# A change to a kernel

A Trainium2 kernel in Tile. Each change is traced through the code before it is run; then its result is given, and at the end why.

## The inputs

From the reference program:

~~~python
D_MODEL = 1024
BATCH = 1
SEQ = 2048
DEPTH = 1
DEC_BATCH = 1
DEC_SEQ = 32
PAST_LEN = 512
CHUNK = 64
HEAD_DIM = 64
A_HEADS = 4
A_WIDTH = A_HEADS * HEAD_DIM
CONV_W = 4
LRU_C = 8.0
B_HEADS = 4
B_WIDTH = B_HEADS * HEAD_DIM
C_HEADS = 8
C_KV_HEADS = 2
C_GROUP = C_HEADS // C_KV_HEADS
C_WIDTH = C_HEADS * HEAD_DIM
C_KV_WIDTH = C_KV_HEADS * HEAD_DIM
WINDOW = 128
D_MIX = A_WIDTH + B_WIDTH + C_WIDTH
IN_SIZES = (A_WIDTH, A_WIDTH, B_WIDTH, B_WIDTH, B_WIDTH, B_WIDTH, C_WIDTH, C_KV_WIDTH, C_KV_WIDTH)
D_IN = sum(IN_SIZES)
D_FF = -(-8 * D_MODEL // (3 * 256)) * 256
ALPHA = (2.0 * DEPTH) ** 0.25
BETA = (8.0 * DEPTH) ** -0.25
LN_EPS = 1e-5
NEG = -1e30
kernel_name = 'hybrid_stream_rglru_retention_swa_step'
_first_inputs = setup_inputs
_narrow_inputs = setup_inputs
~~~

The reference program's inputs, by name, type and shape:

~~~text
x_prompt: float32 [1, 2048, 1024]
x_sample: float32 [1, 32, 1024]
state_conv: float32 [1, 1, 3, 256]
state_lru: float32 [1, 1, 256]
state_ret: float32 [1, 1, 4, 64, 64]
cache_k: float32 [1, 1, 128, 2, 64]
cache_v: float32 [1, 1, 128, 2, 64]
ln_in_g: float32 [1024]
ln_in_b: float32 [1024]
w_in: float32 [1, 1024, 2304]
conv_w: float32 [1, 4, 256]
conv_b: float32 [1, 256]
w_rg_a: float32 [1, 4, 64, 64]
b_rg_a: float32 [1, 256]
w_rg_x: float32 [1, 4, 64, 64]
b_rg_x: float32 [1, 256]
lru_lambda: float32 [1, 256]
ret_gn_g: float32 [1, 256]
ret_gn_b: float32 [1, 256]
sinks: float32 [1, 8]
w_out: float32 [1, 1024, 1024]
ln1_g: float32 [1, 1024]
ln1_b: float32 [1, 1024]
w_gate: float32 [1, 1024, 2816]
w_up: float32 [1, 1024, 2816]
w_down: float32 [1, 2816, 1024]
ln2_g: float32 [1, 1024]
ln2_b: float32 [1, 1024]
~~~

## The kernel

This version passes the check below. Parts that the changes do not touch are left out, as marked.

~~~python
from contextlib import ExitStack
import numpy as np
import concourse.bass as bass
import concourse.tile as tile
from concourse import mybir
from concourse._compat import with_exitstack
F32 = mybir.dt.float32
F32R = mybir.dt.float32r
AF = mybir.ActivationFunctionType
ALU = mybir.AluOpType
AXL = mybir.AxisListType
D = 1024
SEQ = 2048
DEC = 32
HD = 64
KT = D // 128
D_IN = 2304
D_FF = 2816
FT = D_FF // 128
WINDOW = 128
WARM = 5
ALPHA = float(np.float32(2.0 ** 0.25))
EPS = 1e-5
GELU_C = 0.7978845608028654
BLOCKS = (256, 384, 384, 384, 384, 256)
NBLK = len(BLOCKS)
START = tuple(int(x) for x in np.cumsum((0,) + BLOCKS[:-1])) + (256, 1152)
GROUPS = ((0, 22),)
GROUPS0 = ((0, 4), (4, 8), (8, 12), (12, 16), (16, 18), (18, 22))
NUNIT, NSTAGE = 3, 3
FIRST_SHARE, SHARE, LAST_SHARE = 1.4, 1.35, 1.0
GROUPSS = (((0, 3), (3, 6), (6, 9), (9, 12), (12, 15), (15, 17), (17, 19), (19, 22)),) * 2
AFTER = (1, 1)
HALF = 448
PART = 2 * HALF
NPART = 2
NPAIR = 7
NRAW = 6
SM = {}
# ... lines 40 to 45 left out
SM_W = _at
TB = {}
# ... lines 48 to 52 left out
TB_W = _at
def tables():
    t = np.zeros((128, TB_W), np.float64)
    def put(name, a):
        t[:a.shape[0], TB[name][0]:TB[name][1]] = a.reshape(a.shape[0], -1)
# ... lines 58 to 77 left out
def tile_hybrid_step(ctx: ExitStack, tc: tile.TileContext, io, outs):
    nc = tc.nc
    pe, act, dve, pool, sp = nc.tensor, nc.scalar, nc.vector, nc.gpsimd, nc.sync
    cst = ctx.enter_context(tc.tile_pool(name="cst", bufs=1))
    tk = ctx.enter_context(tc.tile_pool(name="tk", bufs=1))
    dr = ctx.enter_context(tc.tile_pool(name="dr", bufs=1, space=bass.MemoryType.DRAM))
    ctx.enter_context(tc.manual_schedule())
    pm = ctx.enter_context(tc.tile_pool(name="pm", bufs=1, space=bass.MemoryType.PSUM))
    lefts, rights = ctx.enter_context(ExitStack()), ctx.enter_context(ExitStack())
    fw = rights.enter_context(tc.tile_pool(name="fw", bufs=1, side="right"))
    fas = rights.enter_context(ExitStack())
    fa = fas.enter_context(tc.tile_pool(name="fa", bufs=1, side="right"))
    mx = lefts.enter_context(tc.tile_pool(name="mx", bufs=1))
    sb = lefts.enter_context(tc.tile_pool(name="sb", bufs=1))
    ps = lefts.enter_context(tc.tile_pool(name="ps", bufs=1, space=bass.MemoryType.PSUM))
    def mmbank():
        return pm.tile([128, 512], F32, name="mm", bufs=4)
    def sdbank():
        return ps.tile([128, 512], F32, name="sd", bufs=4)
    def ptok(b):
        return BLOCKS[b] if b < NBLK else PART
    def ncol(b):
        return ptok(b) + (DEC if b == 0 else 0)
    def ttiles(b):
        t = [(i * 128, 128) for i in range(ptok(b) // 128)]
        return t + ([(ptok(b), DEC)] if b == 0 else [])
    tok, arrived = {}, {}
    side, express, pace = {}, {}, {"rate": 1.5, "credit": 0.0, "turn": [], "twice": False, "factor": 1.0, "turns": 0}
    def row_tile():
        return tk.tile([128, D], F32, name="tok", bufs=11)
    def load_x(b, ts=(0, 1, 2)):
        for t, (c0, rows) in enumerate(ttiles(b)):
            if t not in ts:
                continue
            x = row_tile()
            if c0 < BLOCKS[b]:
                sp.dma_start(x, io["x"][START[b] + c0:START[b] + c0 + 128, :])
            else:
                sp.dma_start(x[:DEC, :], io["xs"])
            tok.setdefault(b, []).append(x)
        arrived[b] = pace["turns"] + 5
    rows1 = {}
    cols0 = dr.tile([128, KT, 256 + DEC], F32, name="cols0")
    cols1 = {(s, th, kh): dr.tile([128, 4, HALF], F32, name=f"cols{s}{th}{kh}")
             for s in range(NPART) for th in range(2) for kh in range(2)}
    def rows_of(b, t):
        key = (0, t) if b == 0 else START[b] // 128 + t
        if key not in rows1:
            rows1[key] = dr.tile([128, D], F32, name="rows" + "_".join(map(str, np.atleast_1d(key))))
        return rows1[key]
    def load_rows(b, ts):
        for t, (c0, rows) in enumerate(ttiles(b)):
            if t in ts:
                x = row_tile()
                sp.dma_start(x[:rows, :], rows_of(b, t)[:rows, :])
                tok.setdefault(b, []).append(x)
                arrived[b] = pace["turns"] + 5
    load_x(0, (0,))
    head = mx.tile([128, 144], F32, name="head")
    ident = head[:, :128]
    g_in, b_in = head[:, 128:136], head[:, 136:144]
    tb = mx.tile([128, TB_W], F32, name="tb")
    sm = mx.tile([128, SM_W], F32, name="sm")
    sp.dma_start(head, io["head"])
    mhalf = cst.tile([128, 4], F32, name="mhalf")
    pool.memset(mhalf, -0.5)
    warm = cst.tile([128, 1], F32, name="warm")
# ... lines 145 to 150 left out
    def T(n):
        return tb[:, TB[n][0]:TB[n][1]]
    def S(n):
        return sm[:, SM[n][0]:SM[n][1]]
# ... lines 155 to 165 left out
    def raw(u):
        return plan[u][0] in "OD" and plan[u][1] == 0
    kept = {}
    def keeps(u):
        kind, b, x = plan[u][:3]
        return kind in "WO" and b == 1 + (x % 2 == 0)
    def known(u):
        kind, b, x = plan[u][:3]
        return kind in "WO" and b > 1 + (x % 2 == 0)
    def unit_pair(u):
        pair = fw.tile([128, 2048], F32R, name="pair", bufs=NUNIT)
        whi[u], wlo[u] = pair[:, 0:1024], pair[:, 1024:2048]
        return pair
    def feed(i):
        while front["dma"] < min(len(plan), i + 6):
# ... lines 181 to 186 left out
            else:
# ... lines 188 to 190 left out
                staged[u] = fw.tile([128, 1024], F32, name="stage", bufs=NSTAGE)
                sp.dma_start(staged[u], plan[u][3])
            front["dma"] += 1
    def first_part(u, tile_=None):
        unit_pair(u)
        act.activation(whi[u], staged[u], AF.Copy)
        front["hi"] = u + 1
    def second_part(u, eng=dve):
        eng.tensor_tensor(wlo[u], staged[u], whi[u].bitcast(F32), op=ALU.subtract)
        pace["credit"] -= 1.25
        front["lo"] = u + 1
        if keeps(u):
            key = plan[u][0], plan[u][2]
            kept[key] = dr.tile([128, 2048], F32, name="kept%s%d" % key)
            for c, w in ((0, whi[u]), (1024, wlo[u])):
                later(lambda c=c, w=w: sp.dma_start(kept[key][:, c:c + 1024], w.bitcast(F32)))
    def split(i):
        while front["hi"] < min(front["dma"], i + NUNIT):
            first_part(front["hi"])
        while front["lo"] < min(front["hi"], i + 2):
            second_part(front["lo"])
    norming = []
    def start(name, gen, fast=0):
        side[name] = gen
        if fast:
            express[name] = fast
        else:
            pace["turn"].append(name)
    def advance(name):
        try:
            c = next(side[name])
            return 0.5 if c is None else c
        except StopIteration:
            del side[name]
            if not express.pop(name, 0):
                pace["turn"].remove(name)
            return 0.0
    def step():
        for name, n in list(express.items()):
            for _ in range(n):
                if name in side:
                    advance(name)
        pace["turns"] += 1
        pace["credit"] = min(pace["credit"], 1.0) + pace["rate"]
        for name in pace["turn"][:]:
            if pace["credit"] <= 0.0:
                break
            pace["turn"].remove(name)
            pace["turn"].append(name)
            pace["credit"] -= advance(name)
    def wait(turns):
        until = pace["turns"] + turns
        while pace["turns"] < until:
            yield 0.0
    def pipeline(gens, every):
        gens, active, n = list(gens), [], 0
        while gens or active:
            if gens and n % every == 0:
                active.append(gens.pop(0))
            cost = 0.0
            for g in active[:]:
                try:
                    c = next(g)
                    cost += 0.5 if c is None else c
                except StopIteration:
                    active.remove(g)
            n += 1
            yield cost
    def drain(*names):
        while any(n in side for n in names):
            before = len(side), norming[:]
            pace["turns"] += 1
            for n in names:
                if n in side:
                    advance(n)
            if norming and norming[0] not in names and (len(side), norming[:]) == before:
                advance(norming[0])
    late = []
    def later(fn):
        late.append(fn)
    def run_late():
        fs = late[:]
        late.clear()
        for f in fs:
            f()
    def bcast(name):
        t = row_tile()
        src = io[name]
        sp.dma_start(t, bass.AP(tensor=src.tensor, offset=src.offset, ap=[[0, 128], [1, D]]))
        return t
    def norm(name, b, g, be):
        while norming or len(tok.get(b, ())) < len(ttiles(b)) or pace["turns"] < arrived.get(b, 0):
            yield 0.0
        norming.append(name)
        n = len(ttiles(b))
        gt, bt = bcast(g), bcast(be)
        here = pace["turns"] + 4
        st = sb.tile([128, n, 2, 6], F32, name="ln_st", bufs=2)
        mv = sb.tile([128, n, 2], F32, name="ln_mv", bufs=2)
        rs = sb.tile([128, n], F32, name="ln_rs", bufs=2)
        def tile_(t, rows):
            x = tok[b][t][:rows, :]
            for i in range(2):
                dve.bn_stats(st[:rows, t, i, :], x[:, i * 512:(i + 1) * 512])
            dve.bn_aggr(mv[:rows, t, :], st[:rows, t])
            dve.tensor_scalar(rs[:rows, t:t + 1], mv[:rows, t, 1:2], EPS, None, op0=ALU.add)
            yield 1.75
            pool.tensor_tensor(rs[:rows, t:t + 1], rs[:rows, t:t + 1], mhalf[:rows, 0:1], op=ALU.pow)
            yield 0.1
            while pace["turns"] < here:
                yield 0.0
            dve.scalar_tensor_tensor(x, x, mv[:rows, t, 0:1], gt[:rows, :], op0=ALU.subtract, op1=ALU.mult)
            yield 1.35
            dve.scalar_tensor_tensor(x, x, rs[:rows, t:t + 1], bt[:rows, :], op0=ALU.mult, op1=ALU.add)
            yield 1.35
        yield from pipeline([tile_(t, rows) for t, (_, rows) in enumerate(ttiles(b))], 1)
        norming.clear()
    def gained(b):
        while norming:
            yield 0.0
        norming.append("g0")
        gt, bt = bcast("ln_in_g"), bcast("ln_in_b")
        yield from wait(4)
        for op, w in ((ALU.mult, gt), (ALU.add, bt)):
            for t, (_, rows) in enumerate(ttiles(b)):
                x = tok[b][t][:rows, :]
                dve.tensor_tensor(x, x, w[:rows, :], op=op)
                yield 1.2
        norming.clear()
    def to_features(b, hi, lo):
        def half(t, c0, rows, h):
            p = (mmbank if b == 1 and t == 2 else sdbank)().rearrange("p (f c) -> p f c", f=4)
            for f in range(4):
                ft = 4 * h + f
                pe.transpose(p[:, f, :rows], tok[b][t][:rows, ft * 128:(ft + 1) * 128], ident[:rows, :rows])
            dst = (slice(None), slice(4 * h, 4 * h + 4), slice(c0, c0 + rows))
            act.activation(hi[dst], p[:, :, :rows], AF.Copy)
            yield 0.1
            dve.tensor_tensor(lo[dst], p[:, :, :rows], hi.bitcast(F32)[dst], op=ALU.subtract)
            yield 0.7
        yield from pipeline([half(t, c0, rows, h) for t, (c0, rows) in enumerate(ttiles(b)) for h in range(2)], 1)
    def hl(b, tag, k=8, bufs=1):
        n = ncol(b)
        at = {"hO": sb, "hA": fa}.get(tag, fw)
        return (at.tile([128, k, n], F32R, name=tag + "h", bufs=bufs),
                at.tile([128, k, n], F32R, name=tag + "l", bufs=bufs))
    def to_memory(b):
        def half(t, c0, rows, h):
# ... lines 339 to 342 left out
            stg = sb.tile([128, 4, 128], F32, name="stg", bufs=3)
# ... lines 344 to 353 left out
            yield 0.1
        yield from pipeline([half(t, c0, rows, h) for t, (c0, rows) in enumerate(ttiles(b)) for h in range(2)], 2)
    hA, hOab, hOc, hB = {}, {}, {}, {}
    def ln0(b):
        yield from norm(f"n{b}", b, "ln_in_g", "ln_in_b")
    def h0(b):
        hA[b] = hl(b, "hA")
        yield from to_features(b, *hA[b])
    def ln1(b):
        yield from norm(f"m{b}", b, "ln1_g", "ln1_b")
        for t, (_, rows) in enumerate(ttiles(b)):
            sp.dma_start(rows_of(b, t)[:rows, :], tok[b][t][:rows, :])
        yield from wait(2)
        yield from to_memory(b)
        del tok[b]
        if b + 3 < NBLK:
            load_x(b + 3)
    def columns0():
        h, l = hB[0] = hl(0, "hA")
        n = ncol(0)
        for k0, k1 in ((0, 3), (3, 6), (6, 8)):
            w = row_tile()[:, :(k1 - k0) * n].rearrange("p (k c) -> p k c", c=n)
            sp.dma_start(w, cols0[:, k0:k1, :])
            yield from wait(4)
            for k in range(k0, k1):
                act.activation(h[:, k, :], w[:, k - k0, :], AF.Copy)
                dve.tensor_tensor(l[:, k, :], w[:, k - k0, :], h[:, k, :].bitcast(F32), op=ALU.subtract)
                yield 0.5
    def ln2(b):
        after = max(b, NBLK - 1) + 1
        ahead = 11 - 2 - len(ttiles(b))
        mine = tok[b]
        gt, bt = bcast("ln2_g"), bcast("ln2_b")
        here = pace["turns"] + 5
        n = len(ttiles(b))
        st = sb.tile([128, n, 2, 6], F32, name="ln_st", bufs=2)
        mv = sb.tile([128, n, 2], F32, name="ln_mv", bufs=2)
        rs = sb.tile([128, n], F32, name="ln_rs", bufs=2)
        more = list(range(len(ttiles(after)))) if after < NBLK + NPART else []
        for _ in range(min(ahead, len(more))):
            load_rows(after, (more.pop(0),))
        def tile_(t, c0, rows):
            x = mine[t][:rows, :]
            for i in range(2):
                dve.bn_stats(st[:rows, t, i, :], x[:, i * 512:(i + 1) * 512])
            dve.bn_aggr(mv[:rows, t, :], st[:rows, t])
            dve.tensor_scalar(rs[:rows, t:t + 1], mv[:rows, t, 1:2], EPS, None, op0=ALU.add)
            yield 1.75
            pool.tensor_tensor(rs[:rows, t:t + 1], rs[:rows, t:t + 1], mhalf[:rows, 0:1], op=ALU.pow)
            yield 0.1
            while pace["turns"] < here:
                yield 0.0
            dve.scalar_tensor_tensor(x, x, mv[:rows, t, 0:1], gt[:rows, :], op0=ALU.subtract, op1=ALU.mult)
            yield 1.35
            dve.scalar_tensor_tensor(x, x, rs[:rows, t:t + 1], bt[:rows, :], op0=ALU.mult, op1=ALU.add)
            yield 1.35
            if c0 < ptok(b):
                sp.dma_start(outs["y"][START[b] + c0:START[b] + c0 + 128, :], x)
            else:
                sp.dma_start(outs["ys"], x)
            mine[t] = None
            if more:
                load_rows(after, (more.pop(0),))
            yield 0.0
        yield from pipeline([tile_(t, c0, rows) for t, (c0, rows) in enumerate(ttiles(b))], 2)
        del gt, bt
        while more:
            load_rows(after, (more.pop(0),))
        del tok[b]
    kb = mx.tile([128, 512], F32, name="kb")
    ks = S("ck")
    axtail = mx.tile([128, 2, 3], F32, name="axtail")
    lru = mx.tile([128, 2], F32, name="lru")
    ret = mx.tile([128, 2, 128], F32, name="ret")
    ret_s = S("ret").rearrange("p (t e) -> p t e", t=2)
    lam = mx.tile([128, 8, 2], F32, name="lam")
    hb = mx.tile([128, 2, 2], F32, name="hb")
    SBUFS = {}
    for kv in range(2):
        SBUFS["e", kv] = mx.tile([128, 2, 193], F32, name=f"sbe{kv}")
        SBUFS["o", kv] = mx.tile([128, 2, 257], F32, name=f"sbo{kv}")
# ... lines 435 to 439 left out
    def prepare(b):
# ... lines 441 to 443 left out
        dve.tensor_scalar(mx, ab, 0.0, None, op0=ALU.max)
        dve.tensor_tensor(ab, ab, l, op=ALU.min)
        yield 0.4
        act.activation(y, ab, AF.Exp)
# ... lines 448 to 467 left out
    def out_ab(b):
        if b not in hOab:
            hOab[b] = hl(b, "hO", 4)
        return hOab[b]
    def parts_o(b, k):
        h, l = (hOab if k < 4 else hOc)[b]
        return h[:, k % 4, :], l[:, k % 4, :], oraw[b][:, k, :] if b in oraw else None
    def mix_a(b):
        P, N = ptok(b), ncol(b)
        L = P if N == P else P + 3 + DEC
        ax, ag = za[b]
        segs = [(0, 0, P)] if N == P else [(0, 0, P), (P + 3, P, DEC)]
        U = sb.tile([128, 2, L], F32, name="a_u")
        A = sb.tile([128, 2, L], F32, name="a_a")
        Q = ax
        def gated(i):
# ... lines 484 to 497 left out
            X = sb.tile([128, L], F32, name="a_x", bufs=2)
# ... lines 499 to 509 left out
            X = sb.tile([128, N], F32, name="a_x", bufs=2)
# ... lines 511 to 540 left out
        yield from pipeline([gated(i) for i in range(2)], 1)
        act.activation(Q[:, :, :L], Q[:, :, :L], AF.Sqrt, scale=0.25)
        yield 0.1
        yield from pipeline([scanned(i) for i in range(2)], 1)
        if b == NBLK - 1:
            sp.dma_start(outs["p_lru"], lru)
        if N > P:
            lru_s = sb.tile([128, 2], F32, name="lru_s")
            pool.tensor_copy(lru_s, Q[:, :, L - 1])
            sp.dma_start(outs["s_lru"], lru_s)
    def mix_b(b):
        P, N = ptok(b), ncol(b)
        z = zb[b]
        bv, bk, bq, bg = (z[:, 2 * i:2 * i + 2, :] for i in range(4))
        for i in range(2):
            X = sb.tile([128, N], F32, name="b_s")
# ... lines 557 to 561 left out
        def chunk(c0, n, state, gi):
            cs = slice(c0, c0 + n)
            vt = sb.tile([128, 2, 128], F32, name="b_v")
            kw = sb.tile([128, 4, 64], F32, name="b_k")
            sm_ = sb.tile([128, 4, 128], F32, name="b_s")
            qw = sb.tile([128, 2, 128], F32, name="b_q")
# ... lines 568 to 602 left out
            st = sb.tile([128, 4, 6], F32, name="b_st")
            mv = sb.tile([128, 4, 2], F32, name="b_mv")
            rs = sb.tile([128, 4], F32, name="b_rs")
# ... lines 606 to 613 left out
            on = sb.tile([128, 4, 64], F32, name="b_o")
# ... lines 615 to 644 left out
    def mix_c(b):
        P, N = ptok(b), ncol(b)
# ... lines 647 to 650 left out
        vt = vtok[b] = sb.tile([128, 3, 128], F32, name="c_v", bufs=2)
# ... lines 652 to 656 left out
        if N > P:
            vs = sb.tile([32, 128], F32, name="c_vs")
# ... lines 659 to 662 left out
            kst = sb.tile([32, 128], F32, name="c_kst")
            act.activation(kst, pk[:DEC, :128], AF.Copy)
            sp.dma_start(outs["s_k"], kst)
        if b == NBLK - 1:
# ... lines 667 to 669 left out
            kt = sb.tile([128, 128], F32, name="c_kst")
# ... lines 671 to 673 left out
        def part(dst, src):
            act.activation(oh[dst], src, AF.Copy)
            yield 0.1
            dve.tensor_tensor(ol[dst], src, oh.bitcast(F32)[dst], op=ALU.subtract)
            yield 0.4
        def chunk(c):
# ... lines 680 to 685 left out
            mx = sb.tile([128, 2, 2], F32, name="c_mx", bufs=3)
            den = sb.tile([128, 2, 2], F32, name="c_den", bufs=3)
# ... lines 688 to 717 left out
            for kv, s in enumerate(bufs):
                pp = sdbank().rearrange("p (k q) -> p k q", k=2)
                pt = sb.tile([128, 2, 256], F32, name="c_pt", bufs=2)
# ... lines 721 to 738 left out
        def sample():
            s = SBUFS["e", 0]
            mx = sb.tile([128, 2, 2], F32, name="c_mx", bufs=3)
            den = sb.tile([128, 2, 2], F32, name="c_den", bufs=3)
# ... lines 743 to 760 left out
            pt = sb.tile([128, 2, 2, 128], F32, name="c_pt", bufs=2)
# ... lines 762 to 774 left out
        yield from pipeline([chunk(c) for c in range(P // 64)] + ([sample()] if N > P else []), 3)
        pool.tensor_copy(kb[:, 0:128], kb[:, P:P + 128])
        yield
    def product(p, wh, wl, xh, xl):
        for x, (w, a) in enumerate(((wh, xh), (wl, xh), (wh, xl))):
            if x == 1 and pace["twice"]:
                step()
            for k in range(8):
                pe.matmul(p, w[:, k, :], a[:, k, :], start=(x == 0 and k == 0), stop=(x == 2 and k == 7))
    def w_unit(b, f, wh, wl):
        P, N = ptok(b), ncol(b)
# ... lines 786 to 790 left out
        if f == 0:
            drain(f"C{b - 1}")
            zc[b] = (sb.tile([128, P // 64, 4, 64], F32, name="zq"),
                     sb.tile([128, 4, DEC], F32, name="zqs") if N > P else None,
                     sb.tile([128, N], F32, name="zv"))
        if f == 10:
            drain(f"B{b - 1}")
            zb[b] = sb.tile([128, 8, N], F32, name="zb")
        if f == 6:
            drain(f"A{b - 1}")
            L = P if N == P else P + 3 + DEC
            za[b] = (sb.tile([128, 2, L + 3], F32, name="zax"), sb.tile([128, 2, N], F32, name="zag"))
# ... lines 803 to 825 left out
    def gu_unit(b, f, s, wh, wl):
        N = ncol(b)
# ... lines 828 to 833 left out
        if s == 0:
            t = gate_bank[f] = fw.tile([128, N], F32, name="g_t", bufs=2)
            act.activation(t, p[:, :N], AF.Tanh, scale=0.5)
            dve.scalar_tensor_tensor(t, t, 1.0, p[:, :N], op0=ALU.add, op1=ALU.mult)
        else:
# ... lines 839 to 846 left out
            if N > ptok(b):
                gs = fw.tile([128, DEC], F32, name="g_s", bufs=6)
# ... lines 849 to 853 left out
        tiles = ttiles(b)
# ... lines 855 to 874 left out
    def accumulate(b, key, half, fresh, only=None):
        for t, (c0, rows) in enumerate(ttiles(b)):
# ... lines 877 to 896 left out
    def whole_o(b):
        P, N = ptok(b), ncol(b)
        oraw[b] = sb.tile([128, 8, DEC], F32, name="oraw")
        for k, (oh, ol) in ((0, hOab[b]), (4, hOc[b])):
            dve.tensor_tensor(oraw[b][:, k:k + 4, :], oh[:, :, P:N].bitcast(F32), ol[:, :, P:N].bitcast(F32),
                              op=ALU.add)
    seq = []
    def q_w(b, f0, f1):
        for f in range(f0, f1):
            seq.append(("W", b, f, io["win"][f]))
    def q_o(b):
        for i in range(8):
            seq.append(("O", b, i, io["wout"][i]))
    def q_d(b, g):
        f0, f1 = GROUPS0[g]
        for half in range(2):
            for x in range((f1 - f0) // 2):
                seq.append(("D", b, (g, half, x), io["wdn"][half * (FT // 2) + f0 // 2 + x]))
    def q_gu(b, a0, a1):
        for f in range(a0, a1):
            seq.append(("G", b, (f, 0), io["wgu"][2 * f]))
            seq.append(("G", b, (f, 1), io["wgu"][2 * f + 1]))
            if f == FT - 1:
                finish("x0")
                do(lambda: first_weights())
            for g, (f0, f1) in enumerate(GROUPS0):
                if f == f1 - 1:
                    q_d(b, g)
    def do(fn):
        seq.append(("do", fn))
    def begin(name, gen, b, fast=0):
        do(lambda: start(f"{name}{b}", gen(b), fast))
    def finish(*names):
        do(lambda: drain(*names))
    def share(x):
        do(lambda: pace.update(factor=x, twice=True))
    def unit_time(kind, b):
        if kind in "WG":
            return 0.024 * (ncol(b) / 2.4 + 14)
        return 1.4 * (ptok(b) // 128) + (0.4 if b == 0 else 0.0)
    def mixers(b):
        return f"A{b}", f"B{b}", f"C{b}"
    def first():
# ... lines 940 to 942 left out
        tiles, N = ttiles(0), ncol(0)
        st = sb.tile([128, 3, 2, 6], F32, name="ln_st", bufs=2)
        mv = sb.tile([128, 3, 2], F32, name="ln_mv", bufs=2)
        rs = sb.tile([128, 3], F32, name="ln_rs", bufs=2)
        banks_ = [mmbank() for _ in range(4)] + [sdbank() for _ in range(4)]
        def applied(t):
            c0, rows = tiles[t]
            x = tok[0][t][:rows, :]
            lo_, hi_ = (slice(0, 512), slice(512, 1024)) if t == 2 else (slice(0, 0), slice(0, 1024))
            dve.scalar_tensor_tensor(mv[:rows, t, 1:2], mv[:rows, t, 0:1], -1.0, rs[:rows, t:t + 1],
                                     op0=ALU.mult, op1=ALU.mult)
            act.activation(x[:, hi_], x[:, hi_], AF.Identity, bias=mv[:rows, t, 1:2], scale=rs[:rows, t:t + 1])
            if t == 2:
                dve.tensor_scalar(x[:, lo_], x[:, lo_], rs[:rows, t:t + 1], mv[:rows, t, 1:2],
                                  op0=ALU.mult, op1=ALU.add)
            for k in range(8):
                pe.transpose(banks_[k][:, c0:c0 + rows], x[:, k * 128:(k + 1) * 128], ident[:rows, :rows])
        for t, (_, rows) in enumerate(tiles):
# ... lines 961 to 973 left out
        whole = sb.tile([128, 8, N], F32, name="zb")
# ... lines 975 to 1035 left out
    def run():
        plan.extend(s for s in seq if s[0] != "do")
        i = 0
        for s in seq:
            if s[0] == "do":
                s[1]()
                continue
            kind, b, x, _ = s
            pace["rate"] = pace["factor"] * unit_time(kind, b) / 2
            feed(i)
            split(i)
            feed(i)
            split(i)
            run_late()
            step()
            wh, wl = whi.pop(i), wlo.pop(i)
            if kind == "W":
                w_unit(b, x, wh, wl)
            elif kind == "G":
                gu_unit(b, *x, wh, wl)
            elif kind == "O":
                half, kp = divmod(x, 4)
                t_unit(b, ("O", half), [parts_o(b, k) for k in (2 * kp, 2 * kp + 1)], wh, wl, staged.get(i),
                       kp == 0, kp == 3)
                if kp == 3:
                    accumulate(b, ("O", half), half, True)
            else:
                g, half, kp = x
                f0, f1 = GROUPS0[g]
                end = f0 + 2 * kp + 2 == f1
                t_unit(b, ("D", half), [G[k] for k in (f0 + 2 * kp, f0 + 2 * kp + 1)], wh, wl, staged.get(i),
                       kp == 0, end)
                if end:
                    accumulate(b, ("D", half), half, g == 0)
            staged.pop(i, None)
            i += 1
        run_late()
        assert not side and not late, (list(side), late)
    xp = pg = wp = None
    def change():
        nonlocal xp, pg
        lefts.close()
        xp = lefts.enter_context(tc.tile_pool(name="xp", bufs=1))
        pg = lefts.enter_context(tc.tile_pool(name="pg", bufs=1, space=bass.MemoryType.PSUM))
        start("x0", columns_first())
    def first_weights():
        nonlocal wp
        fas.close()
        wp = lefts.enter_context(tc.tile_pool(name="wp", bufs=1))
        loads()
        start("w0", (need([(0, 0, n)]) and None for n in ("b11", "t1", "t2")))
    def gbank(n=HALF):
        return pg.tile([128, 512], F32, name="gu", bufs=4)[:, :n]
    def two():
        return xp.tile([128, 2, HALF], F32, name="two", bufs=4)
    X, GT, whole_x = {}, {}, {}
    def factor(n):
        at, c = (xp, 4) if n in ("a11", "s1", "s2", "a12") else (sb, 3)
        X[n] = at.tile([128, 4, HALF], F32R, name="xl", bufs=c), at.tile([128, 4, HALF], F32R, name="xh", bufs=c)
    def columns_first():
# ... lines 1096 to 1098 left out
        b, c, d = (xp.tile([128, 4, HALF], F32, name="g", bufs=3) for _ in range(3))
        for x, th, kh in ((b, 1, 0), (c, 1, 1), (d, 0, 1)):
            yield from wait(4)
            sp.dma_start(x, cols1[0, th, kh])
        whole_x.update(a22=c, s3=b, s4=d)
        for n in ("a11", "s2", "s1", "a12"):
            factor(n)
        yield from wait(5)
        for i in range(2):
            k = slice(2 * i, 2 * i + 2)
            e = two()
            def split(n, w):
                act.activation(X[n][1][:, k, :], w, AF.Copy)
                yield 0.1
                dve.tensor_tensor(X[n][0][:, k, :], w, X[n][1][:, k, :].bitcast(F32), op=ALU.subtract)
                yield 1.1
            dve.tensor_tensor(b[:, k, :], a[i], b[:, k, :], op=ALU.subtract)
            yield from split("a11", a[i])
            dve.tensor_tensor(e, c[:, k, :], b[:, k, :], op=ALU.subtract)
            yield from split("a12", d[:, k, :])
# ... lines 1119 to 1122 left out
    def columns_rest():
        for n in ("a22", "s3", "s4"):
            factor(n)
            act.activation(X[n][1], whole_x[n], AF.Copy)
            yield
            dve.tensor_tensor(X[n][0], whole_x[n], X[n][1].bitcast(F32), op=ALU.subtract)
            yield
# ... lines 1130 to 1143 left out
            def hi(n, x):
                act.activation(X[n][1][:, k, :], w[x], AF.Copy)
            def lo(n, x):
                dve.tensor_tensor(X[n][0][:, k, :], w[x], X[n][1][:, k, :].bitcast(F32), op=ALU.subtract)
            def sums(x, a, b, op=ALU.subtract):
                dve.tensor_tensor(w[x], w[a], w[b], op=op)
# ... lines 1150 to 1176 left out
    def step_more(more):
        owed["more"] = min(owed["more"], 0.0) + 1.3
        while owed["more"] > 0.0:
            c = next(more, None)
            if c is None:
                break
            owed["more"] -= c
# ... lines 1184 to 1186 left out
    def w_load(key, src):
        def fn():
            whole_w[key] = wp.tile([128, 512], F32, name="ww", bufs=NRAW)
            landed[key] = clock["slot"] + 2
            clock["raw"] += 1
            sp.dma_start(whole_w[key], src)
        jobs.append(("load", fn, ()))
    kept_pair = {}
    def new_pair(key):
        at, n = (wp, 3) if clock["made"] % NPAIR < 3 else (sb, NPAIR - 3)
        clock["made"] += 1
        pair = at.tile([128, 2, 512], F32R, name="pair", bufs=n)
        pairs[key] = pair[:, 0, :], pair[:, 1, :]
        clock["pairs"] += 1
        if key[0] == 0 and key[2] in ("t1", "t2", "t3", "t4"):
            kept_pair[key] = pair
        return pair
    def w_hi(key, x):
        def fn():
            new_pair(key)
            act.activation(pairs[key][1], whole_w[x], AF.Copy)
        jobs.append(("pair", fn, (x,)))
    def w_lo(key, x, last=False):
        def fn():
            dve.tensor_tensor(pairs[key][0], whole_w[x], pairs[key][1].bitcast(F32), op=ALU.subtract)
            if last:
                free(x)
        ends[key] = len(jobs)
        jobs.append(("do", fn, (x,)))
    def w_sum(x, a, b, last=None):
        def fn():
            dve.tensor_tensor(whole_w[x], whole_w[a], whole_w[b], op=ALU.subtract)
            if last:
                free(last)
        jobs.append(("do", fn, (a, b)))
    sums = {}
    def w_keep(key):
        def fn():
            sums[key[1:]] = dr.tile([128, 2, 512], F32, name="sum%d%s" % key[1:])
            sp.dma_start(sums[key[1:]], kept_pair[key].bitcast(F32))
        jobs.append(("store", fn, ()))
    def w_known(key):
        def fn():
            sp.dma_start(new_pair(key).bitcast(F32), sums[key[1:]])
        ends[key] = len(jobs)
        jobs.append(("pair", fn, ()))
    def free(x):
        del whole_w[x]
        clock["raw"] -= 1
# ... lines 1236 to 1253 left out
        for x, half, kh in ((a, 0, 0), (b, 1, 0), (c, 1, 1), (d, 0, 1)):
# ... lines 1255 to 1278 left out
    def weights_d(s, g, half):
        f0, f1 = GROUPSS[s][g]
        for f in range(f0, f1 + 1):
            if f < f1:
                w_load((s, f, half), io["wdn"][half * (FT // 2) + f // 2][:, (f % 2) * 512:(f % 2) * 512 + 512])
            if f > f0:
                w_hi((s, f - 1, half), (s, f - 1, half))
                w_lo((s, f - 1, half), (s, f - 1, half), True)
    def loads():
        while clock["next"] < len(jobs) and (jobs[clock["next"]][0] != "load" or clock["raw"] < NRAW):
            kind, fn, _ = jobs[clock["next"]]
            if kind == "load":
                fn()
            clock["next"] += 1
    def job():
        kind, fn, _ = jobs[clock["done"]]
        if kind == "pair" and clock["pairs"] == NPAIR:
            return False
        if kind != "load":
            fn()
        clock["done"] += 1
        return True
    def background(n):
        clock["slot"] += 1
        loads()
        while n and clock["done"] < clock["next"]:
            kind, _, on = jobs[clock["done"]]
            if any(landed.get(k, 0) > clock["slot"] for k in on) or not job():
                break
            n -= kind not in ("load", "store")
    def need(keys):
        for k in keys:
            while clock["done"] <= ends[k]:
                loads()
                assert clock["done"] < clock["next"] and job(), k
        return [pairs[k] for k in keys]
    def drop(keys):
        for k in keys:
            del pairs[k]
            kept_pair.pop(k, None)
            clock["pairs"] -= 1
    def ending(s):
        n = len(GROUPSS[s])
        return range(n - AFTER[s], n)
    def due(s, f):
        return [g for g in range(len(GROUPSS[s]) - AFTER[s]) if GROUPSS[s][g][1] == f]
    ends = {}
    for s_ in range(NPART):
# ... lines 1327 to 1337 left out
    def behind(*fns):
        lag.append(fns)
    def catch_up():
        fs = lag[:]
        lag.clear()
        for fns in fs:
            for f in fns:
                f()
    def gu(s, f):
        bank, v = {}, {}
        def multiply(n, left, right, first):
            if first:
                bank[n] = gbank()
            (wl, wh), = need([(s, f, right)])
            xl, xh = X[left]
            for x, (w, a) in enumerate(((wh, xh), (wl, xh), (wh, xl))):
                for k in range(4):
                    pe.matmul(bank[n], w[:, k * 128:k * 128 + 128], a[:, k, :],
                              start=first and x == 0 and k == 0,
                              stop=x == 2 and k == 3, skip_group_check=not first)
            drop([(s, f, right)])
        def after_p1():
            x = two()
            v["t1"], v["g1"] = x[:, 0, :], x[:, 1, :]
            act.activation(v["t1"], bank["x"], AF.Copy)
        def after_p5():
            x = v["raw"] = two()
            v["u2"], v["p5"] = x[:, 0, :], x[:, 1, :]
            act.activation(v["p5"], bank["z"], AF.Copy)
        def after_p6():
            dve.tensor_tensor(v["u2"], v["t1"], bank["y"], op=ALU.add)
        def after_p2():
            act.activation(v["g1"], bank["x"], AF.Tanh, scale=0.5)
        def after_p4():
            dve.scalar_tensor_tensor(v["g1"], v["g1"], 1.0, bank["x"], op0=ALU.add, op1=ALU.mult)
        def after_p7():
            x = two()
            v["c"], v["g2"] = x[:, 0, :], x[:, 1, :]
            v["u3"] = v["t1"]
            dve.tensor_tensor(v["u3"], v["t1"], bank["y"], op=ALU.add)
            dve.tensor_tensor(v["c"], v["u3"], bank["v"], op=ALU.subtract)
            dve.tensor_tensor(v["p5"], v["u3"], v["p5"], op=ALU.add)
            act.activation(v["g2"], v["c"], AF.Tanh, scale=0.5)
        def after_p3():
            t = GT[f] = xp.tile([128, 2, PART], F32R, name="g", bufs=3)
            dve.tensor_tensor(v["u2"], v["u2"], bank["z"], op=ALU.add)
            dve.scalar_tensor_tensor(v["u2"], v["g1"], 0.5, v["u2"], op0=ALU.mult, op1=ALU.mult)
            dve.scalar_tensor_tensor(v["g2"], v["g2"], 1.0, v["c"], op0=ALU.add, op1=ALU.mult)
            act.activation(t[:, 1, :HALF], v["u2"], AF.Copy)
            dve.scalar_tensor_tensor(v["p5"], v["g2"], 0.5, v["p5"], op0=ALU.mult, op1=ALU.mult)
            act.activation(t[:, 1, HALF:], v["p5"], AF.Copy)
        def low():
            t = GT[f]
            dve.tensor_tensor(t[:, 0, :], v["raw"].rearrange("p a b -> p (a b)"), t[:, 1, :].bitcast(F32),
                              op=ALU.subtract)
        for n, left, right, first, then in (
                ("x", "a11", "b11", True, after_p1), ("z", "s1", "t1", True, after_p5),
                ("y", "s2", "t2", True, after_p6), ("x", "a12", "b21", False, after_p2),
                ("v", "a22", "t4", True, after_p4), ("y", "s3", "t3", False, after_p7),
                ("z", "s4", "b22", False, after_p3)):
            multiply(n, left, right, first)
            catch_up()
            behind(then)
            background(3)
            pace["rate"] = 1.3 if s else 0.6
            step()
            if left == "s2":
                for g in due(s, f):
                    down(s, g)
        behind(low)
    def d_part(s, half, t, fs, bank, first, last):
        for f in fs:
            wl, wh = pairs[s, f, half]
            gl, gh = (GT[f][:, i, t * 128:t * 128 + 128] for i in range(2))
            pe.matmul(bank, gh, wh, start=first and f == fs[0], stop=False)
            pe.matmul(bank, gl, wh, start=False, stop=False)
            pe.matmul(bank, gh, wl, start=False, stop=last and f == fs[-1])
    def d_add(s, half, t, bank, fresh):
        r = tok[NBLK + s][t][:, half * 512:half * 512 + 512]
        if fresh:
            dve.scalar_tensor_tensor(r, r, ALPHA, bank, op0=ALU.mult, op1=ALU.add)
        else:
            dve.tensor_tensor(r, r, bank, op=ALU.add)
    def down(s, g, more=None):
        fs = list(range(*GROUPSS[s][g]))
        catch_up()
        for half in range(2):
            need([(s, f, half) for f in fs])
            banks_ = {}
            if half == 0 and g in ending(s):
                for t in range(5):
                    banks_[t] = mmbank() if t < 4 else gbank(512)
                    d_part(s, half, t, fs[:-1], banks_[t], True, False)
            for t in range(PART // 128):
                if t in banks_:
                    d_part(s, half, t, fs[-1:], banks_[t], False, True)
                else:
                    banks_[t] = mmbank()
                    d_part(s, half, t, fs, banks_[t], True, True)
                name = "y0" if s == 0 else f"y{NBLK + s - 1}"
                while name in side and (half or len(tok.get(NBLK + s, ())) <= t):
                    pace["turns"] += 1
                    advance(name)
                catch_up()
                behind(lambda t=t, b=banks_[t], half=half: d_add(s, half, t, b, g == 0))
                if more:
                    step_more(more)
                background(3)
                pace["rate"] = 1.2
                step()
            drop([(s, f, half) for f in fs])
    def finale(s, g):
        b = NBLK + s
        fs = list(range(*GROUPSS[s][g]))
        need([(s, f, half) for half in range(2) for f in fs])
# ... lines 1453 to 1455 left out
        st = sb.tile([128, n, 4, 6], F32, name="end_st")
        mv = sb.tile([128, n, 2], F32, name="end_mv")
        rs = sb.tile([128, n], F32, name="end_rs")
        def products(t, half, c, bank, fs=fs):
            for f in fs:
                wl, wh = (w[:, c] for w in pairs[s, f, half])
                gl, gh = (GT[f][:, i, t * 128:t * 128 + 128] for i in range(2))
                o = bank[:, :c.stop - c.start]
                pe.matmul(o, gh, wh, start=f == first, stop=False)
                pe.matmul(o, gl, wh, start=False, stop=False)
                pe.matmul(o, gh, wl, start=False, stop=f == last)
        def stats(t, half, c, bank):
            c0, w = half * 512 + c.start, c.stop - c.start
            r = tok[b][t][:, c0:c0 + w]
            dve.tensor_tensor(r, r, bank[:, :w], op=ALU.add)
            for k in range(w // 256):
                dve.bn_stats(st[:, t, c0 // 256 + k, :], r[:, k * 256:k * 256 + 256])
        def scales(t):
            dve.bn_aggr(mv[:, t, :], st[:, t])
            dve.tensor_scalar(rs[:, t:t + 1], mv[:, t, 1:2], EPS, None, op0=ALU.add)
            pool.tensor_tensor(rs[:, t:t + 1], rs[:, t:t + 1], mhalf[:, 0:1], op=ALU.pow)
        def centre(t):
            dve.scalar_tensor_tensor(mv[:, t, 1:2], mv[:, t, 0:1], -1.0, rs[:, t:t + 1],
                                     op0=ALU.mult, op1=ALU.mult)
        def normal(t, c):
            x = tok[b][t][:, c]
            act.activation(x, x, AF.Identity, bias=mv[:, t, 1:2], scale=rs[:, t:t + 1])
        def store(t, c):
            sp.dma_start(outs["y"][START[b] + t * 128:START[b] + t * 128 + 128, c], tok[b][t][:, c])
        def affine(t, c, e0, e1):
            x = tok[b][t][:, c]
            e0.tensor_tensor(x, x, gt[:, c], op=ALU.mult)
            e1.tensor_tensor(x, x, bt[:, c], op=ALU.add)
            store(t, c)
        def whole(t, c):
            x = tok[b][t][:, c]
            dve.scalar_tensor_tensor(x, x, mv[:, t, 0:1], gt[:, c], op0=ALU.subtract, op1=ALU.mult)
            dve.scalar_tensor_tensor(x, x, rs[:, t:t + 1], bt[:, c], op0=ALU.mult, op1=ALU.add)
            store(t, c)
        every = slice(0, 512)
        early = {}
        for t, half in ((0, 0), (0, 1), (1, 0), (1, 1), (2, 0)):
            early[t, half] = mmbank() if len(early) < 4 else gbank(512)
            products(t, half, every, early[t, half], fs[:-1])
        def rest(t, half):
            bank = early.pop((t, half), None)
            if bank is not None:
                products(t, half, every, bank, fs[-1:])
            else:
                bank = mmbank()
                products(t, half, every, bank)
            return bank
        for t in range(n - 1):
            bank = rest(t, 0)
            if t:
                centre(t - 1)
                normal(t - 1, slice(0, 1024))
            stats(t, 0, every, bank)
            if t:
                affine(t - 1, slice(0, 512), dve, pool)
            bank = rest(t, 1)
            stats(t, 1, every, bank)
            scales(t)
            if t:
                affine(t - 1, slice(512, 1024), dve, pool)
        t = n - 1
        bank = mmbank()
        products(t, 0, every, bank)
        centre(t - 1)
        normal(t - 1, slice(0, 1024))
        stats(t, 0, every, bank)
        affine(t - 1, slice(0, 512), dve, pool)
        for c in (slice(0, 256), slice(256, 512)):
            bank = mmbank()
            products(t, 1, c, bank)
            stats(t, 1, c, bank)
        scales(t)
        affine(t - 1, slice(512, 1024), dve, pool)
        centre(t)
        c0, c1, c2 = slice(0, 384), slice(384, 768), slice(768, 1024)
        normal(t, c2)
        whole(t, c0)
        affine(t, c2, pool, pool)
        whole(t, c1)
    run()
    rights.close()
    sb = rights.enter_context(tc.tile_pool(name="sb2", bufs=1, side="right"))
    pace.update(rate=1.9, credit=0.0, twice=False)
    start("x1", columns_rest(), 2)
    for s_ in range(NPART):
        for f_ in range(FT):
            gu(s_, f_)
            if (s_, f_) == (0, 0):
                start("y0", ln2(0))
        if s_ < NPART - 1:
# ... lines 1551 to 1554 left out
            for _ in more_:
                pass
            start(f"y{NBLK + s_}", ln2(NBLK + s_))
        else:
            finale(s_, *ending(s_))
    assert not side and not late, (list(side), late)
def kernel(**inputs):
    import concourse.bacc as _bacc
    from concourse.bass_utils import run_bass_kernel_spmd as _run
    x = {k: np.asarray(v) for k, v in inputs.items()}
    f = np.float32
    def tiles(a):
        return np.moveaxis(a.reshape(a.shape[:-1] + (2, 128)), -1, 0)
    smalls = np.zeros((128, SM_W), f)
    def put(name, a):
        smalls[:a.shape[0], SM[name][0]:SM[name][1]] = a.reshape(a.shape[0], -1)
# ... lines 1571 to 1603 left out
    rows = [np.arange(512)]
    for t in range(4):
        rows += [512 + t * 64 + np.arange(64), 512 + 256 + t * 64 + np.arange(64)]
    rows = np.concatenate(rows)
# ... lines 1608 to 1627 left out
    for n, a in ins.items():
        a = np.ascontiguousarray(a)
        arrays[f"in_{n}"] = a
        io[n] = nc.dram_tensor(f"in_{n}", a.shape, mybir.dt.from_np(a.dtype), kind="ExternalInput").ap()
    for n, s in shapes.items():
        outs[n] = nc.dram_tensor(f"out_{n}", s, F32, kind="ExternalOutput").ap()
# ... lines 1634 to 1637 left out
    def conv(a):
        return np.ascontiguousarray(a.transpose(2, 1, 0)).reshape(1, 1, 3, 256)
    def lru(a):
        return np.ascontiguousarray(a.T).reshape(1, 1, 256)
    def state(a):
        return np.ascontiguousarray(a.transpose(1, 0, 2)).reshape(1, 1, 4, 64, 64)
# ... lines 1644 to 1649 left out
~~~

## The check

Each version is built for the chip and then run in the instruction-level simulator with its race detector on. The run must end, and the outputs must be finite and agree with the reference within bounds. A version can fail by a data race, a semaphore race, a deadlock, NaN or inf, wrong values, a read of memory that it has not written, or a refusal by the build. The simulator fills memory that was never written with NaN and refuses most reads of bytes that still belong to an earlier tile. Tile gives a tile its slot at its first write; tiles of one tag take their slots in the order in which the code first writes them, while other ready work may be reordered; a deadlock over slots is found when the kernel is built. The race detector takes semaphore waits and drains, with what follows from them, as order. Queue order serves between TensorE's matmuls and transposes, except in the row-tile case below; on another engine it does not order a compute instruction's write after an earlier compute instruction's read, whatever the distance. It also counts as data races, when nothing orders them, two engines on one PSUM bank and 32-partition quadrant, reads included; two matmuls from different row tiles of one tiling mode into one bank and quadrant; and two Pool instructions in which different Q7 cores both read or both write the same 16 partitions, the cores being counted from each operand's start partition. A wait on an engine's compute instruction covers its earlier compute instructions. Most reads of SBUF or PSUM bytes last written under another tensor's name are refused, padding included.

## Change 1, to the kernel above

~~~diff
--- before.py
+++ after.py
@@ -102,7 +102,7 @@
         t = [(i * 128, 128) for i in range(ptok(b) // 128)]
         return t + ([(ptok(b), DEC)] if b == 0 else [])
     tok, arrived = {}, {}
-    side, express, pace = {}, {}, {"rate": 1.5, "credit": 0.0, "turn": [], "twice": False, "factor": 1.0, "turns": 0}
+    side, express, pace = {}, {}, {"rate": 1.5, "credit": 0.0, "turn": [], "twice": False, "factor": 1.0, "turns": 0, "most": 1.0}
     def row_tile():
         return tk.tile([128, D], F32, name="tok", bufs=11)
     def load_x(b, ts=(0, 1, 2)):
@@ -231,7 +231,7 @@
                 if name in side:
                     advance(name)
         pace["turns"] += 1
-        pace["credit"] = min(pace["credit"], 1.0) + pace["rate"]
+        pace["credit"] = min(pace["credit"], pace["most"]) + pace["rate"]
         for name in pace["turn"][:]:
             if pace["credit"] <= 0.0:
                 break
@@ -242,7 +242,7 @@
         until = pace["turns"] + turns
         while pace["turns"] < until:
             yield 0.0
-    def pipeline(gens, every):
+    def pipeline(gens, every, apart=False):
         gens, active, n = list(gens), [], 0
         while gens or active:
             if gens and n % every == 0:
@@ -252,10 +252,14 @@
                 try:
                     c = next(g)
                     cost += 0.5 if c is None else c
+                    if apart:
+                        yield cost
+                        cost = 0.0
                 except StopIteration:
                     active.remove(g)
             n += 1
-            yield cost
+            if not apart:
+                yield cost
     def drain(*names):
         while any(n in side for n in names):
             before = len(side), norming[:]
@@ -381,7 +385,7 @@
                 yield 0.5
     def ln2(b):
         after = max(b, NBLK - 1) + 1
-        ahead = 11 - 2 - len(ttiles(b))
+        ahead = 11 - (2 if b else 0) - len(ttiles(b))
         mine = tok[b]
         gt, bt = bcast("ln2_g"), bcast("ln2_b")
         here = pace["turns"] + 5
@@ -394,11 +398,12 @@
             load_rows(after, (more.pop(0),))
         def tile_(t, c0, rows):
             x = mine[t][:rows, :]
-            for i in range(2):
-                dve.bn_stats(st[:rows, t, i, :], x[:, i * 512:(i + 1) * 512])
+            dve.bn_stats(st[:rows, t, 0, :], x[:, 0:512])
+            yield 0.7
+            dve.bn_stats(st[:rows, t, 1, :], x[:, 512:1024])
             dve.bn_aggr(mv[:rows, t, :], st[:rows, t])
             dve.tensor_scalar(rs[:rows, t:t + 1], mv[:rows, t, 1:2], EPS, None, op0=ALU.add)
-            yield 1.75
+            yield 1.05
             pool.tensor_tensor(rs[:rows, t:t + 1], rs[:rows, t:t + 1], mhalf[:rows, 0:1], op=ALU.pow)
             yield 0.1
             while pace["turns"] < here:
@@ -415,7 +420,7 @@
             if more:
                 load_rows(after, (more.pop(0),))
             yield 0.0
-        yield from pipeline([tile_(t, c0, rows) for t, (c0, rows) in enumerate(ttiles(b))], 2)
+        yield from pipeline([tile_(t, c0, rows) for t, (c0, rows) in enumerate(ttiles(b))], 2, True)
         del gt, bt
         while more:
             load_rows(after, (more.pop(0),))
@@ -1084,8 +1089,12 @@
         wp = lefts.enter_context(tc.tile_pool(name="wp", bufs=1))
         loads()
         start("w0", (need([(0, 0, n)]) and None for n in ("b11", "t1", "t2")))
-    def gbank(n=HALF):
-        return pg.tile([128, 512], F32, name="gu", bufs=4)[:, :n]
+    gbanks = {"x": 0, "z": 1, "y": 2, "v": 3}
+    def gbank(role, n=HALF):
+        return pg.tile([128, 512], F32, name="gu%d" % gbanks[role])[:, :n]
+    def turn_banks():
+        x, z, y, v = (gbanks[r] for r in "xzyv")
+        gbanks.update(x=x, z=y, y=v, v=z)
     def two():
         return xp.tile([128, 2, HALF], F32, name="two", bufs=4)
     X, GT, whole_x = {}, {}, {}
@@ -1347,7 +1356,7 @@
         bank, v = {}, {}
         def multiply(n, left, right, first):
             if first:
-                bank[n] = gbank()
+                bank[n] = gbank(n)
             (wl, wh), = need([(s, f, right)])
             xl, xh = X[left]
             for x, (w, a) in enumerate(((wh, xh), (wl, xh), (wh, xl))):
@@ -1404,6 +1413,7 @@
             if left == "s2":
                 for g in due(s, f):
                     down(s, g)
+        turn_banks()
         behind(low)
     def d_part(s, half, t, fs, bank, first, last):
         for f in fs:
@@ -1426,7 +1436,7 @@
             banks_ = {}
             if half == 0 and g in ending(s):
                 for t in range(5):
-                    banks_[t] = mmbank() if t < 4 else gbank(512)
+                    banks_[t] = mmbank() if t < 4 else gbank("x", 512)
                     d_part(s, half, t, fs[:-1], banks_[t], True, False)
             for t in range(PART // 128):
                 if t in banks_:
@@ -1435,7 +1445,7 @@
                     banks_[t] = mmbank()
                     d_part(s, half, t, fs, banks_[t], True, True)
                 name = "y0" if s == 0 else f"y{NBLK + s - 1}"
-                while name in side and (half or len(tok.get(NBLK + s, ())) <= t):
+                while name in side and len(tok.get(NBLK + s, ())) <= t:
                     pace["turns"] += 1
                     advance(name)
                 catch_up()
@@ -1495,7 +1505,7 @@
         every = slice(0, 512)
         early = {}
         for t, half in ((0, 0), (0, 1), (1, 0), (1, 1), (2, 0)):
-            early[t, half] = mmbank() if len(early) < 4 else gbank(512)
+            early[t, half] = mmbank() if len(early) < 4 else gbank("x", 512)
             products(t, half, every, early[t, half], fs[:-1])
         def rest(t, half):
             bank = early.pop((t, half), None)
@@ -1540,7 +1550,7 @@
     run()
     rights.close()
     sb = rights.enter_context(tc.tile_pool(name="sb2", bufs=1, side="right"))
-    pace.update(rate=1.9, credit=0.0, twice=False)
+    pace.update(rate=1.9, credit=0.0, twice=False, most=0.0)
     start("x1", columns_rest(), 2)
     for s_ in range(NPART):
         for f_ in range(FT):
~~~

### Trace

1. Hunks in order.
 - `pace` gains "most", used in `step` as the credit cap.
 - `pipeline` gains `apart`, which yields after every member generator.
 - `ln2` changes `ahead` to `11 - (2 if b else 0) - len(ttiles(b))` (tag "tok", 11 slots). It splits the two `bn_stats` by a yield and calls `pipeline(..., 2, True)`.
 - `gbank` takes a role. The one tag "gu" with 4 buffers becomes four tags gu0 to gu3 with one buffer each, rotated by `turn_banks`. Three callers change, plus `multiply`.
 - `down` drops the `half or` condition.
 - The last `pace.update` sets `most=0.0`.

2. `most`. The key is in the initial dictionary, so every `step` finds it. During `run` it is 1.0, as the old constant. Afterwards credit becomes min(credit, 0) + rate. With rates of 0.6, 1.2 or 1.3 it can still rise above 0 after a debt, so generators keep advancing. Only trace order moves.

3. `pipeline` with `apart`. Could the yield inside `try` swallow something? The `except` catches only StopIteration out of `next(g)`, since the consumer never throws in. A finished member is removed and the copy `active[:]` is safe. With `every` = 2 and `active` empty at an odd n, the loop runs once more without a yield and then adds the next member. It terminates. The other callers use `apart=False` and yield once per round as before.

4. The split statistics. `st[:rows, t, 0, :]` and `st[:rows, t, 1, :]` are both written before `bn_aggr` reads `st[:rows, t]`, all on one generator and one engine, with Tile drawing the dependency. The total cost stays 1.75. No unwritten bytes are read.

5. PSUM banks. Pool pg held 4 banks and now holds four tags of one bank each; with the four "mm" banks that is 8. The rotation starts at x=0, z=1, y=2, v=3. After one turn: z=2, y=3, v=1. After two: z=3, y=1, v=2. After three it is back at the start. x keeps 0.
 Does a reuse meet a reader written later? In `gu(s, f+1)`:
 - The new x takes bank 0, last read in `after_p4`, which is issued by the catch-up following product y/"s3" of the previous f.
 - The new z takes the old y bank, last read in `after_p7`, issued after product z/"b22" of the previous f.
 - The new y takes the old v bank, also last read by `after_p7`.
 - The new v takes the old z bank, read by `after_p3`, issued in the catch-up after the new x product.
 Every reader is traced before the next first write, so each one-slot tag has a release to wait for that lies behind it. This closes.

6. `gbank("x", 512)` in `down` and `finale`. Can "x" still be open? The mid-`gu` call is guarded by `if left == "s2"` and walks `due(s, f)`, whose range stops at `len - AFTER[s]`. The extra-bank branch needs `g in ending(s)`, so it is not taken there and the open x accumulation is not disturbed. After the last `gu`, x was last read in `after_p4`, already traced. The 512 columns fit one bank.

7. The `down` loop. With `half or` gone, a row tile is forced only until `len(tok[NBLK + s]) > t`. That is what `d_add` indexes. `y0` or `y6` may then live on, which later steps advance. For b = 6, `ahead` = 11 - 2 - 7 = 2, unchanged. Its slots: 7 own, 2 broadcasts, 2 loads = 11.

8. Now `ln2(0)`, which runs after `gu(0, 0)`. `after = max(0, 5) + 1` = 6. `ttiles(6)` has `PART // 128` = 7 entries. `ttiles(0)` has 256/128 = 2 plus the DEC entry, so 3. The old `ahead` was 11 - 2 - 3 = 6; the new one is 11 - 0 - 3 = 8. `min(8, 7)` = 7, so all seven loads are written at once.
 Does the "tok" tag have room? Live at that point:
 - `mine = tok[b]`: 3 tiles, each holding a slot since `load_x` or `load_rows`, whatever its row count.
 - `gt, bt = bcast("ln2_g"), bcast("ln2_b")`: `bcast` calls `row_tile()` and writes it with a DMA, so 2 more.
 - `load_rows(6, ...)`: 7 more.
 The sum is 12 against `bufs=11`. The old code reached exactly 3 + 2 + 6 = 11, and its seventh load came from `if more:` after the store of tile 0.

9. Does anything free a slot between the first `bcast` and the seventh load? There is no yield in `ln2` between them; allocations of `st`, `mv`, `rs` are from another tag. The other tiles' last accesses are:
 - `tok[0][0]`: `sp.dma_start(outs["y"]...)` at the end of its `tile_`.
 - `tok[0][1]` and `tok[0][2]`: their stores, later still.
 - `gt` and `bt`: the two `scalar_tensor_tensor` of the last tile.
 - The six rows of part 0: `d_add` in `down`, then the later `ln2(6)`.
 All are traced after the seventh load. Any "tok" tile from the unseen `columns_first` or `accumulate` could only raise the count.

10. Is the wait a cycle or just a delay? The seventh load sits on the `sp` queue, and the store that would release `tok[0][0]` is issued by `sp` behind it. The kernel is under `tc.manual_schedule()`, with the order written by hand. The load waits for a release that needs the store, and the store waits behind the load. Taking `gt` or `bt` instead does not help: their last readers handle `tok[0][2]`, whose DVE work does not pass through `sp`. With rotation the slot wanted is the oldest, `tok[0][0]`; with a free-slot choice, no slot is free when the load is written, as its releases are all later in the hand order. If the builder were free to move the store ahead of the load, the cycle would dissolve; the hand-counted `ahead` argues against that freedom.

11. Weighing. Step 8 gives a certain overrun by one slot, first met when `ln2(0)` is started. Banks, generators and statistics close. The forecast is a slot deadlock on tag "tok", found when the kernel is built; the residual doubt is whether the schedule may reorder the store before the twelfth tile's first write.

Verdict before the run: it deadlocks (chance of passing: 7 in 100).

### Result

The version deadlocked.

~~~text
DeadlockException: Deadlock detected!
Tile tok_10762 (needed by I-10763, InstDMACopy from kernel.py::132) is waiting for a slot of tag 'tok' (without tag= or offset=, a tile's tag is its name) of pool 'tk' (bufs=11); all of that tag's slots are held by tok_10743, tok_10745, tok_10750, tok_10752, tok_10754, tok_10756, tok_10758, tok_10760, tok_8124, tok_8126, tok_8128.
Tile gu0_10902 (needed by I-10903, InstMatmult from kernel.py::1364) is waiting for a slot of tag 'gu0' (without tag= or offset=, a tile's tag is its name) of pool 'pg' (bufs=1); all of that tag's slots are held by gu0_10716.
If the tiles on a line above must be live at the same time, raise bufs= for their tag or give some of them another tag.
  line 1644, in kernel: with tile.TileContext(nc) as tc:
~~~

## Trying a fix

Step 8 found it: `tok_8124`, `tok_8126`, `tok_8128` are likely `mine`, `tok_10743` and `tok_10745` the broadcasts, `tok_10750` to `tok_10760` six loads; `tok_10762` is the seventh. The `gu0_10902` line likely follows from the stalled `sp` queue. Both broadcasts must be counted again.

~~~diff
--- before.py
+++ after.py
@@ -386,5 +386,5 @@
     def ln2(b):
         after = max(b, NBLK - 1) + 1
-        ahead = 11 - (2 if b else 0) - len(ttiles(b))
+        ahead = 11 - 2 - len(ttiles(b))
         mine = tok[b]
         gt, bt = bcast("ln2_g"), bcast("ln2_b")
~~~

`ln2(0)` again writes 3 + 2 + 6 = 11 tiles, and the seventh load follows the store that frees its slot. `down` still advances `y0` until the row it adds to is loaded. The remaining risk is a fault the deadlock hid: the four one-slot bank tags, or rows finished later without `half or`. In the printed lines each bank's last reader is traced before its reuse, so passing is likely. Chance of passing: 87 in 100.

The patched version passed the check.

The run confirms that counting both broadcasts cures the deadlock; the patched version was not run on a chip. It does not prove the other hunks singly. The patch gives up the seventh early load. "`ln2(0)` again writes 3 + 2 + 6 = 11 tiles" is false: the three own tiles had their first writes earlier, and eleven is the number of slots held. "Both broadcasts must be counted again" is too strong: a twelfth buffer in `row_tile` is another place, its space untested.

## Why change 1 failed

The rule that decides the case is that a tag has only its `bufs` slots, and a further tile waits until an earlier one is released; the check's text and the build's message give it. Before the change, the 2 in `ahead` kept two slots for `gt` and `bt`, and `if more:` wrote the last load only behind the store that frees its slot.

On a chip. The build stops while the instructions are being ordered, so no program exists and nothing reaches a chip.

The trace in hindsight. Step 8 decided it, and step 10 rightly closed the cycle through the store on `sp`. One ground in step 10 is weak. It dismisses `gt` and `bt` because their last readers' "DVE work does not pass through `sp`", which by itself would let those slots come free. The likely link is that DVE also carries `w_lo` work reading `whole_w` tiles, which `sp` loads behind the stuck seventh load. The slot choice by rotation was a guess that the outcome did not need. The result settles the doubt of steps 10 and 11: the store was not moved ahead. The bank closure of step 5 stands, since the patched version keeps those tags. Step 1 miscounts the callers of `gbank`: three change in all, in `multiply`, `down` and `finale`, not three besides `multiply`.

To carry over. When a prefetch count under a manual schedule is raised, add up all live tiles of the tag for each block against `bufs`, here the own, broadcast and prefetched ones, and check whether every instruction that could free a slot stands behind the waiting load, on the same queue or through what its own queue waits for.
